# A change to a kernel

A Trainium2 kernel in Tile. Each change is traced through the code before it is run; then its result is given, and at the end why.

## The inputs

From the reference program:

~~~python
D_MODEL = 1024
BATCH = 1
SEQ = 2048
DEPTH = 1
ATTN_HEADS = 8
ATTN_KV_HEADS = 2
ATTN_HEAD_DIM = 64
WINDOW = 128
DN_HEADS = 4
DN_KEY_DIM = 128
DN_VALUE_DIM = 128
CONV_WIDTH = 4
CHUNK = 64
D_FF = 4 * D_MODEL
LN_EPS = 1e-5
RMS_EPS = 1e-6
DEEPNORM_ALPHA = (2 * DEPTH) ** 0.25
DEEPNORM_BETA = (8 * DEPTH) ** -0.25
ATTN_Q_W = ATTN_HEADS * ATTN_HEAD_DIM
ATTN_KV_W = ATTN_KV_HEADS * ATTN_HEAD_DIM
DN_QK_W = DN_HEADS * DN_KEY_DIM
DN_V_W = DN_HEADS * DN_VALUE_DIM
DN_CONV_W = 2 * DN_QK_W + DN_V_W
GATE_W = 2 * D_MODEL
SPLIT_POINTS = (
    ATTN_Q_W,
    ATTN_Q_W + ATTN_KV_W,
    ATTN_Q_W + 2 * ATTN_KV_W,
    ATTN_Q_W + 2 * ATTN_KV_W + DN_CONV_W,
    ATTN_Q_W + 2 * ATTN_KV_W + DN_CONV_W + DN_V_W,
    ATTN_Q_W + 2 * ATTN_KV_W + DN_CONV_W + DN_V_W + DN_HEADS,
    ATTN_Q_W + 2 * ATTN_KV_W + DN_CONV_W + DN_V_W + 2 * DN_HEADS,
)
IN_WIDTH = ATTN_Q_W + 2 * ATTN_KV_W + DN_CONV_W + DN_V_W + 2 * DN_HEADS + GATE_W
_drawn_inputs = setup_inputs
def setup_inputs(seed: int = 0) -> dict:
    key = jax.random.key(seed)
    ks = jax.random.split(key, 16)
    f32 = jnp.float32
    x = jax.random.normal(ks[0], (BATCH, SEQ, D_MODEL), f32)
    w_in = jax.random.normal(ks[1], (DEPTH, D_MODEL, IN_WIDTH), f32) * D_MODEL ** -0.5
    conv_w = jax.random.normal(ks[2], (DEPTH, CONV_WIDTH, DN_CONV_W), f32) * CONV_WIDTH ** -0.5
    attn_sinks = jax.random.normal(ks[3], (DEPTH, ATTN_HEADS), f32) * 0.5
    dn_a_log = jnp.log(jax.random.uniform(ks[4], (DEPTH, DN_HEADS), f32, 1.0, 16.0))
    dt = jnp.exp(jax.random.uniform(ks[5], (DEPTH, DN_HEADS), f32, float(np.log(1e-3)), float(np.log(1e-1))))
    dn_dt_bias = dt + jnp.log(-jnp.expm1(-dt))
    dn_norm_w = 1.0 + 0.02 * jax.random.normal(ks[6], (DEPTH, DN_VALUE_DIM), f32)
    w_attn_out = jax.random.normal(ks[7], (DEPTH, ATTN_Q_W, D_MODEL), f32) * ATTN_Q_W ** -0.5
    w_dn_out = jax.random.normal(ks[8], (DEPTH, DN_V_W, D_MODEL), f32) * DN_V_W ** -0.5
    w_out = jax.random.normal(ks[9], (DEPTH, D_MODEL, D_MODEL), f32) * (D_MODEL ** -0.5 * DEEPNORM_BETA)
    ln1_g = 1.0 + 0.02 * jax.random.normal(ks[10], (DEPTH, D_MODEL), f32)
    ln1_b = 0.02 * jax.random.normal(ks[11], (DEPTH, D_MODEL), f32)
    w_up = jax.random.normal(ks[12], (DEPTH, D_MODEL, D_FF), f32) * D_MODEL ** -0.5
    w_down = jax.random.normal(ks[13], (DEPTH, D_FF, D_MODEL), f32) * (D_FF ** -0.5 * DEEPNORM_BETA)
    ln2_g = 1.0 + 0.02 * jax.random.normal(ks[14], (DEPTH, D_MODEL), f32)
    ln2_b = 0.02 * jax.random.normal(ks[15], (DEPTH, D_MODEL), f32)
    return {"x": x, "w_in": w_in, "conv_w": conv_w, "attn_sinks": attn_sinks,
            "dn_a_log": dn_a_log, "dn_dt_bias": dn_dt_bias, "dn_norm_w": dn_norm_w,
            "w_attn_out": w_attn_out, "w_dn_out": w_dn_out, "w_out": w_out,
            "ln1_g": ln1_g, "ln1_b": ln1_b, "w_up": w_up, "w_down": w_down,
            "ln2_g": ln2_g, "ln2_b": ln2_b}
def setup_inputs(seed=0):
    import zlib
    import numpy as np
    out = dict(_drawn_inputs(seed))
    spreads = {}
    factors = {'attn_sinks': 200.0,
     'dn_a_log': 3.529,
     'dn_norm_w': 26.677,
     'ln1_g': 2.793,
     'ln1_b': 2.695,
     'ln2_g': 23.622,
     'ln2_b': 23.582,
     'w_attn_out': 5.894}
    for name, (base, spread) in spreads.items():
        noise = np.random.default_rng([zlib.crc32(name.encode()), seed]).standard_normal(out[name].shape)
        drawn = base * np.exp(spread * noise) if base else spread * noise
        out[name] = __import__('jax').numpy.asarray(drawn.astype(out[name].dtype))
    for name, factor in factors.items():
        out[name] = (out[name] * factor).astype(out[name].dtype)
    return out
~~~

## The kernel

This version passes the check below. Parts that the changes do not touch are left out, as marked.

~~~python
from contextlib import ExitStack, nullcontext
import concourse.bass as bass
import concourse.tile as tile
from concourse import mybir
from concourse._compat import with_exitstack
from concourse.masks import make_identity
F32 = mybir.dt.float32
F32R = mybir.dt.float32r
AF = mybir.ActivationFunctionType
ALU = mybir.AluOpType
PSUM = bass.MemoryType.PSUM
DRAM = bass.MemoryType.DRAM
P = 128
T = 2048
D = 1024
NK = D // P
TQ = 512
NQ = T // TQ
DFF = 4096
ALPHA = 2.0 ** 0.25
LN_EPS = 1e-5
EPS = 1e-6
NEG = -1e30
COL_AQ, COL_AK, COL_AV = 0, 512, 640
COL_DN, COL_DZ, COL_DB = 768, 2304, 2816
COL_GA, COL_GB = 2824, 3848
def bc(ap, n):
    return ap.unsqueeze(2).to_broadcast([ap.shape[0], ap.shape[1], n])
def bc_mid(ap, n):
    return ap.unsqueeze(1).to_broadcast([ap.shape[0], n, ap.shape[1]])
def flat(ap):
    return ap.rearrange("p a b -> p (a b)")
@with_exitstack
def hybrid_layer(ctx: ExitStack, tc: tile.TileContext, x, w_in, conv_w, sinks, a_log, dt_bias, norm_w,
                 w_attn, w_dn, w_out, ln1_g, ln1_b, w_up, w_down, ln2_g, ln2_b, out):
    nc = tc.nc
    V, A, G, PE = nc.vector, nc.scalar, nc.gpsimd, nc.tensor
    x = x[0]
    out = out[0]
    w_in, w_attn, w_dn, w_out, w_up, w_down = (w[0] for w in (w_in, w_attn, w_dn, w_out, w_up, w_down))
    uid = [0]
    def new(pool, shape, tag, bufs, dt=F32):
        uid[0] += 1
        name = f"{tag}_{uid[0]}"
        n = 1
        for s_ in shape[1:]:
            n *= s_
        if n < 64 and pool in tiny:
            pool = tiny[pool]
        if pool in offchip or n % 32 == 0:
            return pool.tile(shape, dt, tag=tag, name=name, bufs=bufs)
        t = pool.tile([shape[0], -(-n // 32) * 32], dt, tag=tag, name=name, bufs=bufs)[:, 0:n]
        if len(shape) == 2:
            return t
        names = "abc"[0:len(shape) - 1]
        return t.rearrange(f"p ({' '.join(names)}) -> p {' '.join(names)}", **dict(zip(names, shape[1:])))
    offchip = []
    tiny = {}
    dram = ctx.enter_context(tc.tile_pool(name="dram", bufs=1, space=DRAM))
# ... lines 60 to 62 left out
    tg_d = [new(dram, [P, 2 * NK, TQ], f"tg{q}", 1) for q in range(NQ)]
    x1_d = [new(dram, [P, D], f"x1{t}", 1) for t in range(T // P)]
    def pool(stack, name, **kw):
        p_ = stack.enter_context(tc.tile_pool(name=name, bufs=1, reuse_waits="tile", **kw))
        if kw:
            offchip.append(p_)
        return p_
# ... lines 70 to 74 left out
    WB = 2
    NG = 5
    H_EVAC, H_CONV, H_GRAM, H_BI = 6, 36, 12, 300
    H_INV, H_R, H_VN, H_ST = 11, 8, 8, 8
    H_S, H_T, H_O, H_A0, H_X = 24, 20, 10, 100, 3
    HP = 600
    BI = V
    ST = nc.gpsimd
    BO = nc.sync
    LO = V
# ... lines 85 to 87 left out
    def split(raw, hi, lo, lo_eng=None):
        A.activation(hi, raw, AF.Copy)
        (lo_eng or V).tensor_tensor(lo, raw, hi, ALU.subtract)
    wpools = [wpool]
    turn = [0]
    def raw_tile(shape):
        return new(wpools[turn[0] % len(wpools)], [P] + shape, "w", 3 * WB)
    def weights(src, shape, lo_eng=None, load=None):
        raw = raw_tile(shape)
        wp = wpools[turn[0] % len(wpools)]
        turn[0] += 1
        hi = new(wp, [P] + shape, "w", 3 * WB, F32R)
        lo = new(wp, [P] + shape, "w", 3 * WB, F32R)
        with tc.high_priority(offset=HP):
            if load is None:
                nc.sync.dma_start(raw, src)
            else:
                load(raw)
            split(raw, hi, lo, lo_eng)
        return hi, lo
    def acc_bank(shape=(P, TQ)):
        return new(pj, list(shape), "pj", 2)
    def rows(t0):
        return x[t0:t0 + P, :]
    def product(pp, wh, wl, xh, xl, nk, k0=0):
        n = 0
        for k in range(nk):
            for a, b in ((wh, xh), (wh, xl), (wl, xh)):
                PE.matmul(pp, lhsT=a[:, k0 + k, :], rhs=b[k // 4][:, k % 4, :], start=n == 0, stop=n == 3 * nk - 1)
                n += 1
    with ExitStack() as st:
# ... lines 119 to 127 left out
        def start(gen, wait=0):
            streams.append([gen, wait])
        def tick():
            for s_ in list(streams):
# ... lines 132 to 142 left out
        def drive(*fills):
            for fill in fills:
                for n in fill:
                    for _ in range(n):
                        tick()
        def drain():
            n = 0
            while streams:
                tick()
                n += 1
                assert n < 100000
# ... lines 154 to 173 left out
        def only(*gens):
            for gen in gens:
                for n in gen:
                    yield n
# ... lines 178 to 180 left out
        def load_db():
            nc.sync.dma_start(wdb_raw, w_in[:, COL_DB:COL_DB + 8].rearrange("(k p) c -> p k c", p=P))
            split(wdb_raw, wdb[:, :, 0:8], wdb[:, :, 8:16])
        def decay_half(dbp, xt_, kh):
            for k in range(4 * kh, 4 * kh + 4):
                for n in range(2):
                    PE.matmul(dbp, lhsT=wdb[:, k, :], rhs=xt_[n][kh][:, k % 4, :], start=k == 0 and n == 0, stop=k == 7 and n == 1)
                    yield 1
# ... lines 189 to 239 left out
        junk = new(sb, [P, P], "junk", 1)
        for q in range(NQ):
            xh, xl = xn
            done = {}
            def count(key):
                done[key] = done.get(key, 0) + 1
            def reached(key, n):
                return lambda: done.get(key, 0) >= n
# ... lines 248 to 268 left out
            def small(tag, bufs=1):
                return new(sb, [P, 4, 4], tag, bufs)
            def bank(shape=(P, 4, P)):
                return new(ps, list(shape), "d", 4)
            def t2(dt=F32):
                return new(sb, [P, 4, P], "t2", 6, dt)
# ... lines 275 to 278 left out
            def decay_proj():
                yield from decay_half(dbp0, (xh, xl), 1)
                start(decay(dbp0), 6)
                yield 1
# ... lines 283 to 342 left out
            def token_major(src):
                tp = bank()
                for c in range(4):
                    PE.transpose(tp[:, c, :], src[:, c, :], ident)
                return tp
            def key(h, which):
                dst = kq[:, h, :, which * P:which * P + P]
                def later():
                    tp = token_major(dst)
                    ssum = (ssk, ssq)[which]
                    for c in range(4):
                        A.activation(junk, tp[:, c, :], AF.Square, accum_out=ssum[:, c, h:h + 1])
                    if which == 0:
                        V.tensor_tensor(kd[:, :, h, :], tp, bc(kdec[:, :, h], P), ALU.mult)
                    count("qk")
                    return
                    yield
                def evac(pp):
                    conv((4, 0)[which] + h, dst, pp)
                    start(later(), H_CONV)
                return proj(COL_DN + ((4, 0)[which] + h) * P, evac, LO if which and h < 2 else G)
            def value(h):
                def later(vf):
                    tp = token_major(vf)
                    V.tensor_tensor(vs[:, :, h, :], tp, bc(vsc[:, :, h], P), ALU.mult)
                    count("v")
                    return
                    yield
                def evac(pp):
                    vf = new(sb, [P, 4, P], "vf", 1)
                    conv(8 + h, vf, pp)
                    start(later(vf), H_CONV)
                return proj(COL_DN + (8 + h) * P, evac, LO)
# ... lines 376 to 384 left out
                def halves(c, hp):
                    src = kq[:, 2 * hp:2 * hp + 2, c, :]
                    hi, lo = (t2(F32R).rearrange("p (h w) t -> p h (w t)", h=2) for _ in range(2))
                    split(src, hi, lo, V)
                    return hi, lo
# ... lines 390 to 458 left out
            def four(lhsT, rhs):
                r = bank()
                for h in range(4):
                    PE.matmul(r[:, h, :], lhsT=lhsT(h), rhs=rhs(h), start=True, stop=True)
                return r
# ... lines 464 to 505 left out
            def scan():
                nonlocal state
                yield reached("v", 4)
                for c in range(4):
# ... lines 510 to 531 left out
                    state = new(sb, [P, 4, P], "state", 2)
                    if s_old is not None:
                        for h in range(4):
                            V.scalar_tensor_tensor(state[:, h, :], s_old[:, h, :], egl[:, c, h:h + 1], sp[:, h, :], ALU.mult, ALU.add)
                    else:
                        V.tensor_copy(state, sp)
                    op = four(lambda h: at[:, c, h, :], lambda h: vn[:, h, :])
                    if s_old is not None:
                        V.tensor_tensor(o, op, o, ALU.add)
                    else:
                        V.tensor_copy(o, op)
                    sso = new(sb, [P, 4], "sso", 2)
                    for h in range(4):
                        A.activation(junk, o[:, h, :], AF.Square, accum_out=sso[:, h:h + 1])
                    V.scalar_tensor_tensor(sso, sso, 1.0 / P, eqc[:, c, :], ALU.mult, ALU.add)
                    ro = new(sb, [P, 4], "ro", 2)
# ... lines 548 to 553 left out
            def gate(h):
                def later(dz):
                    otp = bank()
                    for c in range(4):
                        PE.transpose(otp[:, c, :], vs[:, c, h, :], ident)
                    V.scalar_tensor_tensor(dz, flat(otp), nw[:, 0:1], dz, ALU.mult, ALU.mult)
                    ST.dma_start(yb_d[q][:, h, :], dz)
                    return
                    yield
                def evac(pp):
                    th = new(late, [P, TQ], "th", 1)
                    A.activation(th, pp, AF.Tanh, scale=0.5)
                    dz = new(late, [P, TQ], "dz", 2)
                    V.scalar_tensor_tensor(dz, th, 1.0, pp, ALU.add, ALU.mult)
                    start(later(dz), reached("on", 1))
                return proj(COL_DZ + h * P, evac)
            def merge_gate(m):
                def evac(pp):
                    tg = new(late, [P, TQ], "tg", 2)
                    A.activation(tg, pp, AF.Tanh, scale=0.5)
                    ST.dma_start(tg_d[q][:, m, :], tg)
                return proj(COL_GA + m * P, evac)
            def keys_evac(pp):
# ... lines 577 to 580 left out
                for j in range(2):
                    src = pp[64 * j:64 * j + 64, :]
                    own = slice(64 * j, 64 * j + 64)
                    oth = slice(64 - 64 * j, 128 - 64 * j)
                    A.activation(kh_all[own, j, P:], src, AF.Copy)
                    A.activation(kh_all[oth, j, P:], src, AF.Copy)
# ... lines 587 to 589 left out
                def later(vf):
                    vtp = new(ps, [P, 4, P], "at", 2)
                    for c in range(4):
                        PE.transpose(vtp[:, c, :], vf[:, c, :], ident)
                    for j in range(2):
                        src = vtp[:, :, 64 * j:64 * j + 64]
                        hi = v_all[:, 1:5, j, 64 * j:64 * j + 64]
                        A.activation(hi, src, AF.Copy)
                        V.tensor_tensor(v_all[:, 1:5, j, 64 - 64 * j:128 - 64 * j], src, hi, ALU.subtract)
                    count("av")
                    return
                    yield
# ... lines 602 to 605 left out
            def query(i):
                def evac(pp):
                    qs_ = new(sb, [P, 2, TQ], "qs", 4, F32R)
                    for hh in range(2):
                        own = slice(64 * hh, 64 * hh + 64)
                        oth = slice(64 - 64 * hh, 128 - 64 * hh)
                        A.activation(qs_[own, hh, :], pp[own, :], AF.Copy, scale=-0.125)
                        V.scalar_tensor_tensor(qs_[oth, hh, :], pp[own, :], -0.125, qs_[own, hh, :], ALU.mult, ALU.subtract)
                    qtiles[i] = qs_
                return proj(COL_AQ + i * P, evac)
            def attend(par):
                yield reached("av", 1)
                yield reached("gram", 1)
                yield (H_A0 if q < NQ - 1 else 20) + par * (H_S + H_T + H_O) // 2
                for i in range(4):
                    j = i // 2
                    yield lambda: i in qtiles
                    yield H_EVAC
                    qs_ = qtiles[i]
                    jr = slice(64 * j, 64 * j + 64)
                    jo = slice(64 - 64 * j, 128 - 64 * j)
                    for n in range(par, 4, 2):
                        qsl = slice(n * P, (n + 1) * P)
                        ksl = slice(n * P, n * P + 256)
                        sp = new(ps, [P, 2, 256], "at", 2)
                        for hh in range(2):
                            PE.matmul(sp[:, hh, :], lhsT=qs_[:, hh, qsl], rhs=kh_all[:, j, ksl], start=True, stop=False)
                            PE.matmul(sp[:, hh, :], lhsT=qs_[:, hh, qsl], rhs=kl_all[:, j, ksl], start=False, stop=True)
                        pr = new(sb, [P, 2, P + 1], "pr", 2)
                        G.tensor_copy(pr[:, :, P], nsink[:, 2 * i:2 * i + 2])
                        mx = new(sb, [P, 6], "mx", 2)
                        first = q == 0 and n == 0
                        A.activation(pr[:, :, 0:P], sp[:, :, P:], AF.Copy)
                        if first:
                            none = new(sb, [P, 2, P], "ot", 2)
                            G.memset(none, -NEG)
                        V.copy_predicated(pr[:, :, 0:P], later_key, none if first else sp[:, :, 0:P])
                        V.tensor_reduce(mx[:, 0:2], pr, mybir.AxisListType.X, ALU.min)
                        for hh in range(2):
# ... lines 645 to 655 left out
                        parts = [(own, n + 1)]
                        if not first:
                            prev = new(sb, [P, 2, 2, P], "ptl", 2, F32R)
                            G.affine_select(r4(prev), r4(own), [[0, 4], [-1, P]], ALU.is_gt, 0.0, 0, 1)
# ... lines 660 to 664 left out
                        for t, kb in parts:
                            for s_ in range(2):
                                PE.matmul(flat(op), lhsT=v_all[:, kb, j, :], rhs=flat(t[:, s_]), start=m == 0, stop=m == 2 * len(parts) - 1)
                                m += 1
                        ot = new(sb, [P, 2, P], "ot", 2)
# ... lines 670 to 674 left out
            def matrices():
                yield reached("decay", 1)
                yield from decay_matrices()
            def delta():
                yield reached("qk", 8)
                yield reached("dec", 4)
                yield 4
                yield from gram()
            first = key(0, 1)
            if q == 0:
                start(transpose_x(0, 1, xn), 3)
                for _ in range(12):
                    next(first)
                    tick()
                drain()
# ... lines 690 to 696 left out
            fills += [query(0), query(1)] + [value(h) for h in range(4)]
            mg = [merge_gate(m) for m in range(2 * NK)]
            fills += mg[0:NG] + [query(2), query(3)] + mg[NG:]
            fills += [gate(h) for h in range(4)]
            if q + 1 < NQ:
                xn = ([], [])
                drive(*fills[:-2])
                for f in fills[-2:]:
                    n = 0
                    while n < 12:
                        for _ in range(next(f)):
                            tick()
                        n += 1
# ... lines 710 to 712 left out
                drive(decay_half(dbp0, xn, 0))
            else:
                drive(*fills)
            drain()
# ... lines 717 to 720 left out
    lnpool = pool(ctx, "lnpool")
    lnt = pool(ctx, "lnt")
    offchip.append(lnt)
    wpools[:] = [wpool, wpool2]
    x1t_d = [new(dram, [P, 2, 2, 4, TQ], f"x1t{s}", 1) for s in range(2)]
    xsum_d = [new(dram, [P, 4, 4 * TQ], f"xsum{s}", 1) for s in range(2)]
    def slot(dt=F32R):
        t = new(wpools[turn[0] % 2], [P, 2, TQ], "w", 3 * WB, dt)
        turn[0] += 1
        return t
    def xslot(i, shape=(2, 4, TQ), dt=F32R):
        p_ = (xpool2, xpool2, xpool, xpool, xpool3, xpool3, xpool3)[i]
        return new(p_, [P] + list(shape), f"x{i}", 1, dt)
    rall = new(rpool, [P, 4, D], "r", 1)
    rn = [0]
    def row_tile():
        rn[0] += 1
        return rall[:, (rn[0] - 1) % 4, :]
    def layer_norm(*args, **kw):
        for _ in norm_steps(*args, **kw):
            pass
    def norm_steps(r, gt, bt_, mh, dst, stats=None, halves=False):
        if stats is None:
            stats = new(lnt, [P, 2, 6], "bn", 2)
            for i in range(2):
                V.bn_stats(stats[:, i, :], r[:, i * 512:(i + 1) * 512])
        mv = new(lnt, [P, 2], "mv", 2)
        V.bn_aggr(mv, stats.rearrange("p a b -> p (a b)"))
        rs = new(lnt, [P, 1], "rs", 2)
        V.tensor_scalar(rs, mv[:, 1:2], LN_EPS, None, ALU.add)
        G.tensor_tensor(rs, rs, mh, ALU.pow)
        yield
        parts = [slice(0, 512), slice(512, 1024)] if halves else [slice(0, D)]
        for c in parts:
            V.scalar_tensor_tensor(r[:, c], r[:, c], mv[:, 0:1], gt[:, c], ALU.subtract, ALU.mult)
        for c in parts:
            V.scalar_tensor_tensor(r[:, c], r[:, c], rs, bt_[:, c], ALU.mult, ALU.add)
            (nc.sync if halves else ST).dma_start(dst[:, c], r[:, c])
    def block_sums(t):
        G.tensor_tensor(t[:, 0], t[:, 1], t[:, 0], ALU.subtract)
        G.tensor_tensor(t[:, 1], t[:, 3], t[:, 1], ALU.subtract)
        yield
        G.tensor_tensor(t[:, 3], t[:, 3], t[:, 0], ALU.subtract)
        G.tensor_tensor(t[:, 2], t[:, 2], t[:, 3], ALU.subtract)
    def x_sums(s, tile_, n):
        for c in range(4 * TQ // n):
            cs = slice(c * n, c * n + n)
            t = tile_(c)
            G.dma_start(t, x1t_d[s].rearrange("p a b k t -> p (a b) (k t)")[:, :, cs])
            yield
            yield from block_sums(t)
            ST.dma_start(xsum_d[s][:, :, cs], t)
            yield
    SEVEN = (("A11", "B11", "X"), ("S1", "T1", "Z"), ("S2", "T2", "X"), ("A12", "B21", "Y"),
             ("S3", "T3", "X"), ("S4", "B22", "Z"), ("A22", "T4", "X"))
    LEFT = [a for a, _, _ in SEVEN]
    RIGHT = [b for _, b, _ in SEVEN]
    HOME = {"B11": 0, "T1": 1, "T2": 2, "T3": 3, "B21": 4, "B22": 5, "T4": 6}
    SUMS = {"T1": 0, "T3": 1, "T4": 2, "T2": 3}
    def x_source(s, name):
        if name in SUMS:
            return xsum_d[s][:, SUMS[name], :]
        return x1t_d[s][:, int(name[1]) - 1, int(name[2]) - 1].rearrange("p k t -> p (k t)")
    def x_half(s, i, hf, dst, raw):
        name = RIGHT[i]
        cs = slice(hf * D, hf * D + D)
        nc.sync.dma_start(raw, x_source(s, name)[:, cs])
        yield
        if hf == 0:
# ... lines 790 to 796 left out
    def x_operand(s, name, dst, raws, q, rest=0):
# ... lines 798 to 800 left out
        dst[name] = (hi, lo)
        parts = [(raw, slice(i * D, i * D + D)) for i, raw in enumerate(raws)]
        for raw, cs in parts:
            q.dma_start(raw, src[:, cs])
# ... lines 805 to 807 left out
        for raw, cs in parts:
            A.activation(hi[:, cs], raw, AF.Copy)
        yield
        for raw, cs in parts:
            V.tensor_tensor(lo[:, cs], raw, hi[:, cs], ALU.subtract)
    def run(steps):
        for _ in steps:
            pass
    xops = [{}, {}]
    norms = []
    gt = new(lnpool, [P, D], "lng", 1)
    bt_ = new(lnpool, [P, D], "lnb", 1)
    mh = new(lnt, [P, 24], "mh", 1)[:, 0:1]
    new(lnt, [P, 8], "pad", 1)
    with ExitStack() as st:
        sb = pool(st, "b_sb")
        ps = pool(st, "b_ps", space=PSUM)
        def prepare(q):
            ys = []
            for i, src in enumerate((ya_d[q], yb_d[q])):
                t = xslot(2 * (q % 2) + i)
                yh, yl = t[:, 0], t[:, 1]
                for hf in range(2):
                    hs = slice(2 * hf, 2 * hf + 2)
                    raw = stage[:, 2 * i + hf]
                    if q == 0:
                        with tc.high_priority(offset=HP):
                            loads.append(nc.sync.dma_start(raw, src[:, hs, :]))
                    else:
                        G.dma_start(raw, src[:, hs, :])
                    split(raw, yh[:, hs, :], yl[:, hs, :])
                ys.append((yh, yl))
            return ys
        stage = xslot(5, (4, 2, TQ), F32)
        turned = []
        loads = []
        ready = prepare(0)
        V.memset(mh, -0.5)
        tgs = xslot(4, (8, TQ), F32)
        tgn = 0
        def turn_rows(r, t):
            s, th, tb = t // 8, t // 4 % 2, t % 4
            for kh in range(2):
                ps_ = acc_bank((P, 4, P))
                for k in range(4):
                    PE.transpose(ps_[:, k, :], r[:, (kh * 4 + k) * P:(kh * 4 + k + 1) * P], ident)
                xt = new(sb, [P, 4, P], "xt", 2)
                A.activation(xt, ps_, AF.Copy)
                G.dma_start(x1t_d[s][:, kh, th, :, tb * P:tb * P + P], xt)
        for q in range(NQ):
            t0 = q * TQ
            ys = ready
            lastq = q == NQ - 1
            mgh = xslot(6, (NK, TQ))
            mgl = new(sb, [P, NK, TQ], "mgl", 1, F32R)
            if q == NQ - 1:
                sums = x_sums(0, lambda c: stage[:, 2 * (c % 2):2 * (c % 2) + 2].rearrange("p a b t -> p (a b) t"), TQ)
            for m in range(NK):
                gates = []
                for i in range(2):
                    th = tgs[:, tgn % 6, :]
                    tgn += 1
                    lastg = G.dma_start(th, tg_d[q][:, i * NK + m, :])
                    gates.append(th)
                if q == 0 and m == 6:
                    with tc.issue_after(lastg.ins):
                        G.dma_start(gt, ln1_g[0].partition_broadcast(P))
                        G.dma_start(bt_, ln1_b[0].partition_broadcast(P))
                if m > 0 and norms:
                    r, t = norms.pop(0)
                    layer_norm(r, gt, bt_, mh, x1_d[t])
                    turned.append((r, t, m + 3))
                if turned and turned[0][2] <= m:
                    turn_rows(*turned.pop(0)[:2])
                if m == 4 and not lastq:
                    with tc.issue_after(lastg.ins):
                        ready = prepare(q + 1)
                if lastq:
                    next(sums, None)
                    next(sums, None)
                ms = slice(m * P, (m + 1) * P)
                def load_y(raw):
                    wa = w_attn.rearrange("(j t d) c -> j d t c", j=2, t=4)
                    for j in range(2):
                        nc.sync.dma_start(raw[64 * j:64 * j + 64, 0:4, :], wa[j][:, :, ms])
                    nc.sync.dma_start(raw[:, 4:8, :], w_dn[:, ms].rearrange("(k p) c -> p k c", p=P))
                with (tc.issue_after(loads[-1].ins) if q == 0 and m >= 2 else nullcontext()):
                    wh, wl = weights(None, [NK, P], load=load_y)
                for i in range(2):
                    yh, yl = ys[i]
                    pp = new(ps, [P, TQ], "b", 6)
                    product(pp, wh, wl, [yh], [yl], 4, 4 * i)
                    V.scalar_tensor_tensor(gates[i], gates[i], 1.0, pp, ALU.add, ALU.mult)
                V.tensor_tensor(gates[0], gates[0], gates[1], ALU.add)
                A.activation(mgh[:, m, :], gates[0], AF.Copy, scale=0.5)
                V.scalar_tensor_tensor(mgl[:, m, :], gates[0], 0.5, mgh[:, m, :], ALU.mult, ALU.subtract)
            while turned:
                turn_rows(*turned.pop(0)[:2])
            early = iter(("B11", "T1", "T2", "T3", "B21")) if lastq else iter(())
            ne = 0
            if lastq:
                for _ in sums:
                    pass
            rt = []
            for tb in range(4):
                r = row_tile()
                with tc.issue_after(lastg.ins):
                    G.dma_start(r, rows(t0 + tb * P))
                rt.append(r)
            with tc.manual_schedule(engines={V.engine, A.engine}) if lastq else nullcontext():
                def out_weights(n):
                    ch, kk = divmod(n, 4)
                    cs = slice(ch * 512, ch * 512 + 512)
                    return weights(w_out[kk * 256:kk * 256 + 256, cs].rearrange("(k p) c -> p k c", p=P), [2, 512])
                ready_w = [out_weights(0), out_weights(1)]
                begun = []
                for ch in range(2):
                    cs = slice(ch * 512, ch * 512 + 512)
                    accs = [new(ps, [P, 512], "b", 6) for _ in range(4)]
                    for kk in range(4):
                        wh, wl = ready_w.pop(0)
                        if ch * 4 + kk + 2 < 8:
                            ready_w.append(out_weights(ch * 4 + kk + 2))
                        for steps in begun:
                            run(steps)
                        begun = []
                        name = next(early, None)
                        if name:
                            with tc.issue_after(lastg.ins):
                                begun.append(x_operand(0, name, xops[0], [flat(stage[:, 2 * (ne % 2) + i]) for i in range(2)], G))
                                next(begun[0])
                            ne += 1
                        for tb in range(4):
                            ts_ = slice(tb * P, tb * P + P)
                            for k in range(2):
                                kg = 2 * kk + k
                                for n, (a, b) in enumerate(((mgh, wh), (mgh, wl), (mgl, wh))):
                                    PE.matmul(accs[tb], lhsT=a[:, kg, ts_], rhs=b[:, k, :], start=kg == 0 and n == 0, stop=kg == 7 and n == 2)
                    for tb in range(4):
                        V.scalar_tensor_tensor(rt[tb][:, cs], rt[tb][:, cs], ALPHA, accs[tb], ALU.mult, ALU.add)
            for tb in range(4):
                norms.append((rt[tb], q * 4 + tb))
    NG = DFF // TQ
    NP = DFF // 256
# ... lines 952 to 956 left out
    def up_weights(p, dst):
        r = [slot(F32) for _ in range(2)]
        for i in range(2):
            c0 = p * 256 + i * P
            nc.sync.dma_start(r[i].rearrange("p a (k c) -> p (a k) c", c=P), w_up[:, c0:c0 + P].rearrange("(k p) c -> p k c", p=P))
        a11, a12, a21, a22 = r[0][:, 0, :], r[0][:, 1, :], r[1][:, 0, :], r[1][:, 1, :]
        raw = {}
        def hi(name, src):
            t = slot()
            dst[name] = (t[:, 0, :], t[:, 1, :])
            raw[name] = src
            A.activation(t[:, 0, :], src, AF.Copy)
        def lo(name):
            h, l = dst[name]
            V.tensor_tensor(l, raw[name], h, ALU.subtract)
# ... lines 972 to 999 left out
    BEFORE = 6
    def down_sums():
        jobs = [(g, k, slice(ch * 256, ch * 256 + 256)) for g in range(NG) for k in range(2) for ch in range(2)]
        def load(g, k, cs):
            t = row_tile().rearrange("p (n c) -> p n c", n=4)
            for i in range(2):
                src = w_down[g * TQ + k * 256 + i * P:g * TQ + k * 256 + i * P + P, :]
                G.dma_start(t[:, 2 * i:2 * i + 2, :], src.rearrange("p (j c) -> p j c", j=2)[:, :, cs])
            return t
        ready_t = None
        for i, (g, k, cs) in enumerate(jobs):
            t = ready_t or load(g, k, cs)
            yield
            steps = block_sums(t)
            next(steps)
            yield
            ready_t = load(*jobs[i + 1]) if BEFORE <= i < len(jobs) - 1 else None
            run(steps)
            ST.dma_start(wsum_d[g][:, :, k, cs], t)
            yield "turn" if i == BEFORE - 1 else None
    def late_rows(r0):
        xin = row_tile()
# ... lines 1022 to 1026 left out
        for kh in range(2):
# ... lines 1028 to 1032 left out
            yield
    def hidden(g, tq, dst):
        s, u = tq // 2, tq % 2
        def load(i):
            n = min(2, len(LEFT) - i)
            raw = slot(F32)
            nc.sync.dma_start(raw[:, 0:n], h_d[g][s][:, u, i:i + n].rearrange("p n k c -> p n (k c)"))
            return raw
        def hi(i):
            h, l = slot(), slot()
            for n in range(2):
                dst[LEFT[i + n]] = (h[:, n, :], l[:, n, :])
            A.activation(h, raw, AF.Copy)
            return h, l
        def lo(parts):
            V.tensor_tensor(parts[1], raw_, parts[0], ALU.subtract)
        raw = load(0)
        yield
        yield
        parts, raw_ = hi(0), raw
        raw = load(2)
        yield
        lo(parts)
        yield
        parts, raw_ = hi(2), raw
        raw = load(4)
        yield
        lo(parts)
        yield
        parts, raw_ = hi(4), raw
        raw = load(6)
        yield
        lo(parts)
# ... lines 1066 to 1074 left out
    def down_operand(g, i, dst, raw):
        name = RIGHT[i]
        o = dn[0] % 8
        dn[0] += 1
        while len(dx) <= o // 2:
            dx.append(xslot(len(dx), (2, 2, 2, TQ)))
        t = dx[o // 2][:, o % 2]
        dst[name] = (t[:, 0], t[:, 1])
        if name in SUMS:
            nc.sync.dma_start(raw, wsum_d[g][:, SUMS[name]])
        else:
            nc.sync.dma_start(raw, wd[g][int(name[1]) - 1][int(name[2]) - 1])
        yield
        yield
        A.activation(t[:, 0], raw, AF.Copy)
        yield
        V.tensor_tensor(t[:, 1], raw, t[:, 0], ALU.subtract)
        yield
    def side_work():
        rest = list(norms)
        for r, t in rest:
            steps = norm_steps(r, gt, bt_, mh, x1_d[t])
            next(steps)
            yield
            yield
            run(steps)
            yield
            yield
# ... lines 1103 to 1108 left out
    ENGINES = {e.engine for e in (V, A, G, nc.sync)}
    bops, hops = {}, {}
    ahead = []
    def go_on():
        for steps in list(ahead):
            if next(steps, ahead) is ahead:
                ahead.remove(steps)
    with ExitStack() as st:
        sb = pool(st, "u_sb")
        st.enter_context(tc.manual_schedule(engines=ENGINES))
        all_wops, loaded = [{}], []
        def load_up(n):
            all_wops.append({})
            loaded.append(up_weights(n % NP, all_wops[-1]))
            next(loaded[-1])
        run(up_weights(0, all_wops[0]))
        load_up(1)
        for name in ("B22", "T4"):
            ahead.append(x_operand(0, name, xops[0], [flat(slot(F32)) for _ in range(2)], nc.sync, 2))
        go_on()
        side = side_work()
        part = None
        halves, places = [], []
        BEGIN = [1, 2, 2, 3, 3, 4, 5, 5, 6, 7, 8, 9, 10, 11]
        def turn_half(at):
            h = at + 4
            if h == 0:
                assert part == "turn"
                places.extend([row_tile() for _ in range(4)] + [new(lnpool, [P, D], name, 1) for name in ("lng", "lnb")])
            halves.append(x_half(1, h // 2, h % 2, xops[1], places[h % 6]))
            next(halves[-1])
        after = []
        for s in range(2):
            xo = xops[s]
            for p in range(NP):
                wo = all_wops.pop(0)
                turn_over = s == 0 and p == NP - 1
                final = s == 1 and p == NP - 1
                banks = {b: new(fps, [P, TQ], b, 2) for b in "XYZ"}
                kept, h = {}, {}
                g, k2 = p // 2, p % 2
                def tile_c():
                    return new(sb, [P, TQ], "c", 11)
                def keep(name, bank):
                    kept[name] = tile_c()
                    A.activation(kept[name], bank, AF.Copy)
                def out_block(name, bank, other):
                    c = h[name] = tile_c()
                    if other is None:
                        A.activation(c, bank, AF.Relu)
                    else:
                        V.tensor_tensor(c, bank, kept[other], ALU.add)
                        A.activation(c, c, AF.Relu)
                    A.activation(c, c, AF.Square)
                def storing(g=g, s=s, k2=k2):
                    def store(name, t):
                        nc.sync.dma_start(h_d[g][s][:, :, LEFT.index(name), k2, :], t.rearrange("p (u c) -> p u c", u=2))
                    return store
                store = storing()
                def h_sums(h=h, store=store, eng=G if turn_over else V):
                    s1 = tile_c()
                    eng.tensor_tensor(s1, h["A21"], h["A22"], ALU.add)
# ... lines 1171 to 1180 left out
                    yield
                for n, (a, b, bank) in enumerate(SEVEN):
                    dst = banks[bank]
                    ah, al = wo[a]
                    if b not in xo:
                        go_on()
                    bh, bl = xo[b]
                    first = n in (0, 1, 3)
                    for k in range(4):
                        ks = slice(k * P, k * P + P)
                        xs = slice(k * TQ, k * TQ + TQ)
                        for m, (l, r) in enumerate(((ah, bh), (ah, bl), (al, bh))):
                            PE.matmul(dst, lhsT=l[:, ks], rhs=r[:, xs], start=first and k == 0 and m == 0,
                                      stop=k == 3 and m == 2, skip_group_check=not first)
                    for steps in after:
                        next(steps, None)
                    at = (s * NP + p - (NP - 1)) * 7 + n
                    for _ in range(BEGIN.count(at)):
                        ahead.append(halves.pop(0))
                    go_on()
                    if n == 0:
                        ahead.append(hidden(0, 0, hops) if final else loaded.pop(0))
                        if final:
                            next(ahead[-1])
                    if n == 6 and s * NP + p + 2 < 2 * NP:
                        load_up(s * NP + p + 2)
                    if n == 0:
# ... lines 1208 to 1213 left out
                        out_block("A11", dst, "P1")
                        store("A11", h["A11"])
                    elif n == 4:
                        out_block("A22", dst, "P5")
                        store("A22", h["A22"])
                    elif n == 5:
                        out_block("A21", dst, "U2")
                    else:
                        out_block("A12", dst, None)
                        store("A12", h["A12"])
                        after = [h_sums()]
                    if -4 <= at < 10:
                        turn_half(at)
                    if at >= 13 and not final:
                        next(side, None)
                        next(side, None)
                    elif part != "turn" and n < 6:
                        part = next(side)
                    if final:
                        if n == 0:
                            lnc = [new(lnpool, [P, D], "lng", 1), new(lnpool, [P, D], "lnb", 1)]
                        for i in {0: (0, 1), 3: (2, 3), 6: (4, 5)}.get(n, ()):
                            ahead.append(down_operand(0, i, bops, lnc[i % 2].rearrange("p (k c) -> p k c", k=2)))
                            next(ahead[-1])
                if final:
                    for steps in after:
                        run(steps)
        assert next(side, None) is None
    fstack.close()
    with ExitStack() as st:
        sb = pool(st, "d_sb")
        ps = pool(st, "d_ps", space=PSUM)
        st.enter_context(tc.manual_schedule(engines=ENGINES))
        acc = {}
        def tiles_of(tq):
            return [8 * (tq // 2) + 4 * half + 2 * (tq % 2) + j for half in range(2) for j in range(2)]
        def load_acc(tq):
            big = acc[tq] = xslot(3 + tq, (4, D), F32) if tq else new(rpool, [P, 4, D], "r", 1)
            for i, t in enumerate(tiles_of(tq)):
                (nc.sync if tq else G).dma_start(big[:, i, :], x1_d[t])
        touched = set()
        def add(tq, half, ch, bank):
            dst = acc[tq][:, 2 * half:2 * half + 2, ch * TQ:ch * TQ + TQ]
            V.scalar_tensor_tensor(dst, dst, 1.0 if (tq, half, ch) in touched else ALPHA, bank, ALU.mult, ALU.add)
            touched.add((tq, half, ch))
        def norm_out(r, t, end):
            junk = new(sb, [P, D], "dr", 5)
            st_ = new(lnt, [P, 4], "st", 4)
            A.activation(junk, r, AF.Copy, accum_out=st_[:, 0:1])
            yield
            V.tensor_scalar(st_[:, 1:2], st_[:, 0:1], -1.0 / D, None, ALU.mult)
            V.scalar_tensor_tensor(junk, r, st_[:, 1:2], gt, ALU.add, ALU.mult)
            A.activation(r, r, AF.Square, bias=st_[:, 1:2], accum_out=st_[:, 2:3])
            yield
            V.tensor_scalar(st_[:, 3:4], st_[:, 2:3], 1.0 / D, LN_EPS, ALU.mult, ALU.add)
            G.tensor_tensor(st_[:, 3:4], st_[:, 3:4], mh, ALU.pow)
            yield
            if end:
                V.scalar_tensor_tensor(r, junk, st_[:, 3:4], bt_, ALU.mult, ALU.add)
                nc.sync.dma_start(out[t * P:t * P + P, :], r)
                return
            A.activation(junk, junk, AF.Copy, scale=st_[:, 3:4])
            yield
            G.tensor_tensor(r, junk, bt_, ALU.add)
            ST.dma_start(out[t * P:t * P + P, :], r)
            yield
        load_acc(0)
        for g in range(NG):
            bo = bops
            bops = {}
            last = g == NG - 1
            if g == 2:
                gt = new(lnpool, [P, D], "lng", 1)
                nc.sync.dma_start(gt, ln2_g[0].partition_broadcast(P))
                bt_ = new(lnpool, [P, D], "lnb", 1)
                nc.sync.dma_start(bt_, ln2_b[0].partition_broadcast(P))
            for tq in range(4):
                ho = hops
                hops = {}
                end = last and tq == 3
                tl = tiles_of(tq)
                banks = {"X": new(ps, [P, 2, TQ], "X", 2), "Y": new(ps, [P, 2, TQ], "Y", 1), "Z": new(ps, [P, 2, TQ], "Z", 1)}
                stats = [new(lnt, [P, 2, 6], f"bl{j}", 1) for j in range(2)] if end else None
                for n, (a, b, bank) in enumerate(SEVEN):
                    if a not in ho or b not in bo:
                        go_on()
                    ah, al = ho[a]
                    bh, bl = bo[b]
                    first = n in (0, 1, 3)
                    dst = banks[bank]
                    for j in range(2):
                        for k in range(2):
                            ks = slice(k * 256 + j * P, k * 256 + j * P + P)
                            for m, (l, r) in enumerate(((ah, bh), (ah, bl), (al, bh))):
                                PE.matmul(dst[:, j], lhsT=l[:, ks], rhs=r[:, k], start=first and k == 0 and m == 0,
                                          stop=k == 1 and m == 2, skip_group_check=not first)
                    go_on()
                    if n == 0 and not end:
                        ahead.append(hidden(g + (tq + 1) // 4, (tq + 1) % 4, hops))
                        next(ahead[-1])
                    add(tq, *((0, 0), (1, 1), (0, 1), (0, 0), (1, 1), (0, 1), (1, 0))[n], dst)
                    if g == 0 and tq < 3 and n == 1:
                        load_acc(tq + 1)
                    if last and n == 5:
                        ahead += [norm_out(acc[tq][:, j, :], tl[j], end) for j in range(2)]
                    if end and n == 4:
                        for j in range(2):
                            V.bn_stats(stats[j][:, 1, :], acc[tq][:, 2 + j, TQ:])
                    if last and n == 6:
                        for j in range(2):
                            r, t = acc[tq][:, 2 + j, :], tl[2 + j]
                            if end:
                                V.bn_stats(stats[j][:, 0, :], r[:, 0:TQ])
                                ahead.append(norm_steps(r, gt, bt_, mh, out[t * P:t * P + P, :], stats[j], True))
                            else:
                                ahead.append(norm_out(r, t, end))
                    if g == 0 and tq == 0 and n == 0:
                        ahead.append(down_operand(0, 6, bo, new(sb, [P, 2, TQ], "dr", 5)))
                        next(ahead[-1])
                    if not last:
                        i = 0 if (tq, n) == (1, 3) else n + 1 if tq == 3 and n < 6 else None
                        if i is not None:
                            ahead.append(down_operand(g + 1, i, bops, new(sb, [P, 2, TQ], "dr", 5)))
                            next(ahead[-1])
        while ahead:
            go_on()
_INS = ["x", "w_in", "conv_w", "attn_sinks", "dn_a_log", "dn_dt_bias", "dn_norm_w", "w_attn_out", "w_dn_out", "w_out",
        "ln1_g", "ln1_b", "w_up", "w_down", "ln2_g", "ln2_b"]
_OUTS = [((1, 2048, 1024), "float32")]
def kernel(**inputs):
    import numpy as _np
    import concourse.bacc as _bacc
    import concourse.tile as _tile
    from concourse import mybir as _mybir
    from concourse.bass_utils import run_bass_kernel_spmd as _run
    nc = _bacc.Bacc("TRN2", target_bir_lowering=False, num_devices=1)
    arrays, args = {}, []
    for name in _INS:
        a = _np.ascontiguousarray(inputs[name])
        arrays[f"in_{name}_dram"] = a
        args.append(nc.dram_tensor(f"in_{name}_dram", a.shape, _mybir.dt.from_np(a.dtype), kind="ExternalInput").ap())
    for i, (shape, dtype) in enumerate(_OUTS):
        dt = _mybir.dt.from_np(_np.dtype(dtype))
        args.append(nc.dram_tensor(f"out_{i}_dram", shape, dt, kind="ExternalOutput").ap())
    with _tile.TileContext(nc) as tc:
        hybrid_layer(tc, *args)
    r = _run(nc, [arrays], core_ids=[0])
    got = tuple(r.results[0][f"out_{i}_dram"] for i in range(len(_OUTS)))
    return got[0]
~~~

## The check

Each version is built for the chip and then run in the instruction-level simulator with its race detector on. The run must end, and the outputs must be finite and agree with the reference within bounds. A version can fail by a data race, a semaphore race, a deadlock, NaN or inf, wrong values, a read of memory that it has not written, or a refusal by the build. The simulator fills memory that was never written with NaN and refuses most reads of bytes that still belong to an earlier tile. Tile gives a tile its slot at its first write; tiles of one tag take their slots in the order in which the code first writes them, while other ready work may be reordered; a deadlock over slots is found when the kernel is built.

## Change 1, to the kernel above

~~~diff
--- before.py
+++ after.py
@@ -854,6 +854,15 @@
                 xt = new(sb, [P, 4, P], "xt", 2)
                 A.activation(xt, ps_, AF.Copy)
                 G.dma_start(x1t_d[s][:, kh, th, :, tb * P:tb * P + P], xt)
+        def y_weights(m):
+            ms = slice(m * P, (m + 1) * P)
+            def load_y(raw):
+                wa = w_attn.rearrange("(j t d) c -> j d t c", j=2, t=4)
+                for j in range(2):
+                    nc.sync.dma_start(raw[64 * j:64 * j + 64, 0:4, :], wa[j][:, :, ms])
+                loads.append(nc.sync.dma_start(raw[:, 4:8, :], w_dn[:, ms].rearrange("(k p) c -> p k c", p=P)))
+            with (tc.issue_after(loads[-1].ins) if len(loads) < 20 else nullcontext()):
+                return weights(None, [NK, P], load=load_y)
         for q in range(NQ):
             t0 = q * TQ
             ys = ready
@@ -867,8 +876,14 @@
                 for i in range(2):
                     th = tgs[:, tgn % 6, :]
                     tgn += 1
-                    lastg = G.dma_start(th, tg_d[q][:, i * NK + m, :])
+                    if q > 0 or m > 2:
+                        lastg = G.dma_start(th, tg_d[q][:, i * NK + m, :])
                     gates.append(th)
+                wy = y_weights(m) if q == 0 else None
+                if q == 0 and m < 3:
+                    with tc.issue_after(loads[-1].ins):
+                        for i, th in enumerate(gates):
+                            loads.append(nc.sync.dma_start(th, tg_d[q][:, i * NK + m, :]))
                 if q == 0 and m == 6:
                     with tc.issue_after(lastg.ins):
                         G.dma_start(gt, ln1_g[0].partition_broadcast(P))
@@ -885,14 +900,7 @@
                 if lastq:
                     next(sums, None)
                     next(sums, None)
-                ms = slice(m * P, (m + 1) * P)
-                def load_y(raw):
-                    wa = w_attn.rearrange("(j t d) c -> j d t c", j=2, t=4)
-                    for j in range(2):
-                        nc.sync.dma_start(raw[64 * j:64 * j + 64, 0:4, :], wa[j][:, :, ms])
-                    nc.sync.dma_start(raw[:, 4:8, :], w_dn[:, ms].rearrange("(k p) c -> p k c", p=P))
-                with (tc.issue_after(loads[-1].ins) if q == 0 and m >= 2 else nullcontext()):
-                    wh, wl = weights(None, [NK, P], load=load_y)
+                wh, wl = wy or y_weights(m)
                 for i in range(2):
                     yh, yl = ys[i]
                     pp = new(ps, [P, TQ], "b", 6)
@@ -1256,7 +1264,7 @@
             dst = acc[tq][:, 2 * half:2 * half + 2, ch * TQ:ch * TQ + TQ]
             V.scalar_tensor_tensor(dst, dst, 1.0 if (tq, half, ch) in touched else ALPHA, bank, ALU.mult, ALU.add)
             touched.add((tq, half, ch))
-        def norm_out(r, t, end):
+        def norm_out(r, t):
             junk = new(sb, [P, D], "dr", 5)
             st_ = new(lnt, [P, 4], "st", 4)
             A.activation(junk, r, AF.Copy, accum_out=st_[:, 0:1])
@@ -1268,15 +1276,12 @@
             V.tensor_scalar(st_[:, 3:4], st_[:, 2:3], 1.0 / D, LN_EPS, ALU.mult, ALU.add)
             G.tensor_tensor(st_[:, 3:4], st_[:, 3:4], mh, ALU.pow)
             yield
-            if end:
-                V.scalar_tensor_tensor(r, junk, st_[:, 3:4], bt_, ALU.mult, ALU.add)
-                nc.sync.dma_start(out[t * P:t * P + P, :], r)
-                return
             A.activation(junk, junk, AF.Copy, scale=st_[:, 3:4])
             yield
             G.tensor_tensor(r, junk, bt_, ALU.add)
             ST.dma_start(out[t * P:t * P + P, :], r)
             yield
+        norms_ = []
         load_acc(0)
         for g in range(NG):
             bo = bops
@@ -1293,7 +1298,7 @@
                 end = last and tq == 3
                 tl = tiles_of(tq)
                 banks = {"X": new(ps, [P, 2, TQ], "X", 2), "Y": new(ps, [P, 2, TQ], "Y", 1), "Z": new(ps, [P, 2, TQ], "Z", 1)}
-                stats = [new(lnt, [P, 2, 6], f"bl{j}", 1) for j in range(2)] if end else None
+                stats = [new(lnt, [P, 2, 6], f"bl{j}", 1) for j in range(4)] if end else None
                 for n, (a, b, bank) in enumerate(SEVEN):
                     if a not in ho or b not in bo:
                         go_on()
@@ -1314,19 +1319,18 @@
                     add(tq, *((0, 0), (1, 1), (0, 1), (0, 0), (1, 1), (0, 1), (1, 0))[n], dst)
                     if g == 0 and tq < 3 and n == 1:
                         load_acc(tq + 1)
-                    if last and n == 5:
-                        ahead += [norm_out(acc[tq][:, j, :], tl[j], end) for j in range(2)]
-                    if end and n == 4:
+                    rows_ = [acc[tq][:, j, :] for j in range(4)]
+                    if last and not end and n >= 5:
+                        ahead += [norm_out(rows_[2 * (n - 5) + j], tl[2 * (n - 5) + j]) for j in range(2)]
+                    if end and n >= 3:
                         for j in range(2):
-                            V.bn_stats(stats[j][:, 1, :], acc[tq][:, 2 + j, TQ:])
-                    if last and n == 6:
-                        for j in range(2):
-                            r, t = acc[tq][:, 2 + j, :], tl[2 + j]
-                            if end:
-                                V.bn_stats(stats[j][:, 0, :], r[:, 0:TQ])
-                                ahead.append(norm_steps(r, gt, bt_, mh, out[t * P:t * P + P, :], stats[j], True))
-                            else:
-                                ahead.append(norm_out(r, t, end))
+                            half, ch = ((0, 0), (1, 1), (0, 1), (1, 0))[n - 3]
+                            V.bn_stats(stats[2 * half + j][:, ch, :], rows_[2 * half + j][:, ch * TQ:ch * TQ + TQ])
+                    if end and n >= 5:
+                        for j in range(2 * (n - 5), 2 * (n - 5) + 2):
+                            t = tl[j]
+                            norms_.append(norm_steps(rows_[j], gt, bt_, mh, out[t * P:t * P + P, :], stats[j], True))
+                            next(norms_[-1])
                     if g == 0 and tq == 0 and n == 0:
                         ahead.append(down_operand(0, 6, bo, new(sb, [P, 2, TQ], "dr", 5)))
                         next(ahead[-1])
@@ -1335,8 +1339,9 @@
                         if i is not None:
                             ahead.append(down_operand(g + 1, i, bops, new(sb, [P, 2, TQ], "dr", 5)))
                             next(ahead[-1])
-        while ahead:
-            go_on()
+        assert not ahead
+        for steps in norms_:
+            run(steps)
 _INS = ["x", "w_in", "conv_w", "attn_sinks", "dn_a_log", "dn_dt_bias", "dn_norm_w", "w_attn_out", "w_dn_out", "w_out",
         "ln1_g", "ln1_b", "w_up", "w_down", "ln2_g", "ln2_b"]
 _OUTS = [((1, 2048, 1024), "float32")]
~~~

### Trace

1. Hunks in order.
- Hunk 1: new `y_weights(m)`; the `w_dn` load is appended to `loads`; `tc.issue_after(loads[-1].ins)` applies while `len(loads) < 20`. Tag "w" (6 slots), Sync queue.
- Hunk 2: gate loads for q=0, m<3 move from the GpSimd queue to Sync; for q=0 `y_weights` is traced before the norm block. Touches `tgs`, `lastg`, `loads`.
- Hunk 3: `wh, wl = wy or y_weights(m)`.
- Hunks 4, 5: `norm_out` loses `end`; new list `norms_`.
- Hunk 6: `stats` grows from 2 to 4 tiles `bl0..bl3` in `lnt`.
- Hunk 7: at the end tile all four rows use `bn_stats` and `norm_steps`; tags "mv" and "rs", 2 slots each.
- Hunk 8: `while ahead` becomes `assert not ahead`, then `run(steps)` over `norms_`.

2. Is `lastg` bound before use? At q=0 it is first assigned at m=3. Its first use is `if m == 4 and not lastq: with tc.issue_after(lastg.ins)`, then m=6. Bound in time.

3. Ordering chain on Sync. `prepare(0)` leaves 4 entries in `loads`. m=0: 5, then 7 after the gates; m=1: 10; m=2: 13; m=3..7: 14 to 18; q=1 m=0: 19; m=1: 20; afterwards no edge. Every edge points to an earlier traced DMA. The weights of m=2 need "w" slots released by the matmuls of m=0; those need stage loads and a "b" PSUM slot, both earlier in the chain. The gates of m=0 are issued before the weights of m=1, so nothing in the chain waits on a later entry. At q=1 m=0 the edge is to the `w_dn` load of q=0 m=7, long past.

4. Gate data. m=0,1,2 write `tgs` rows 0..5 with `tg_d[0][:, i*8+m, :]`, the same sources as before. `enumerate(gates)` rebinds `i` and `th` only; later loops rebind `i`. m=3 writes rows 0, 1 from GpSimd after the readers of m=0, an ordinary dependency inside one tile. An fp32 to fp32 copy needs no cast, so Sync is a legal queue.

5. Statistics at the end tile. `add` visits (half, ch): n=0 (0,0), 1 (1,1), 2 (0,1), 3 (0,0), 4 (1,1), 5 (0,1), 6 (1,0). The last add of each block is at n=3, 4, 5, 6, matching `((0, 0), (1, 1), (0, 1), (1, 0))[n - 3]`, and `bn_stats` is traced after `add`. At n=5 rows 0, 1 have ch 0 (n=3) and ch 1 (n=5); at n=6 rows 2, 3 have ch 1 (n=4) and ch 0 (n=6). Each `stats[j]` is fully written before `bn_aggr`. Two more tiles of 48 bytes per partition are small growth.

6. Does `assert not ahead` hold? `norm_out` has 5 yields, so it needs 6 `go_on` calls to be removed. For g=7, tq=2, rows 0, 1 are appended at n=5 after that step's `go_on`, rows 2, 3 at n=6. Rows 0, 1 get tq=2 n=6, then tq=3 n=0..4: removed at n=4. Rows 2, 3 get tq=3 n=0..5: removed at n=5. `hidden(7, 3)` is appended at tq=2 n=0 with one `next`; then 6 calls in tq=2 and at least 7 in tq=3, 14 in all. The printed part has 7 yields; lines 1066 to 1074 are left out, so its exact length cannot be counted. No `down_operand` is added when `last`. The printed generators are all empty by the end.

7. The removed `while ahead` loop carried the second halves of the end norms two at a time. Now each `norm_steps` is advanced once, to its `yield`, and finished only after the loops. Before the yield:
`mv = new(lnt, [P, 2], "mv", 2)`, `V.bn_aggr(mv, ...)`, `rs = new(lnt, [P, 1], "rs", 2)`, `V.tensor_scalar(rs, mv[:, 1:2], ...)`, `G.tensor_tensor(rs, rs, mh, ALU.pow)`.
After it: `V.scalar_tensor_tensor(r[:, c], r[:, c], mv[:, 0:1], ...)` and `V.scalar_tensor_tensor(r[:, c], r[:, c], rs, ...)`.
`lnt` is in `offchip`, so `pool.tile` receives `bufs=2` as written.

8. Trace order on VectorE at g=7, tq=3:
- n=5: add, bn_stats rows 0, 1, bn_aggr mv0 (slot A), rs0, bn_aggr mv1 (slot B), rs1.
- n=6: add, bn_stats rows 2, 3, bn_aggr mv2, rs2, bn_aggr mv3, rs3.
- after the loops: the last readers of mv0 and rs0, then those of rows 1, 2, 3.
Four "mv" tiles and four "rs" tiles are live in trace order against two slots each. In the passing version the end tile started two `norm_steps` only (rows 0, 1 used tag "st", 4 slots), so two slots sufficed.

9. Can the third tile get a slot? mv2 takes a slot at its first write, `bn_aggr` on VectorE. That needs the release of mv0, which follows mv0's last reader, `scalar_tensor_tensor` on row 0, also on VectorE and traced later. In data terms that reader depends only on mv0, `gt` and row 0, so a freely reordering scheduler could run it ahead of `bn_aggr` for mv2. The block, however, is entered under `st.enter_context(tc.manual_schedule(engines=ENGINES))` with `ENGINES = {e.engine for e in (V, A, G, nc.sync)}`, and the new `for steps in norms_: run(steps)` sits inside that same `with ExitStack()`. The name, and the hand interleaving with `go_on` that only these blocks use, indicate the listed engines keep trace order. The Trainium skill, page "PSUM — Partial Sum Buffer", states that the VectorE queue is strict FIFO. With that order, `bn_aggr(mv2)` stands ahead of mv0's last reader on one queue and waits for the release that reader would give. The same cycle holds for rs2 against rs0. No printed line breaks it.

10. Remaining places. `norm_out` for tq=0..2 keeps indices `tl[0..1]` at n=5 and `tl[2..3]` at n=6, and the same "dr" and "st" use as before. At the end tile the two "dr" `junk` tiles of rows 0, 1 are gone, which lowers pressure. Output rows `out[t*128:(t+1)*128]` are each written once, in two column halves from Sync.

11. Weighing. The merge-phase changes and the statistics indices close. The assert could fire only through the unprinted tail of `hidden`, and the count of 14 makes that unlikely; all instructions are traced before scheduling, so it would come first if it fired. The slot cycle on "mv" and "rs" follows on every schedule that keeps VectorE in trace order, and would be found when the kernel is built. The version would pass only if the manual schedule still let the row-0 reader move ahead of `bn_aggr(mv2)`. The forecast is a deadlock over slots.

Verdict before the run: it deadlocks (chance of passing: 14 in 100).

### Result

The version deadlocked.

~~~text
DeadlockException: Deadlock detected!
Tile mv_3898_23876 (needed by I-23877, InstBNStatsAggregate from kernel.py::748) is waiting for a slot of tag 'mv' of pool 'lnt' (bufs=2); all of that tag's slots are held by mv_3894_23851, mv_3896_23856.
If the tiles on a line above must be live at the same time, raise bufs= for their tag or give some of them another tag.
  line 1363, in kernel: with _tile.TileContext(nc) as tc:
~~~

## Trying a fix

Steps 8 and 9 found it: `mv_3898_23876`, first written by `InstBNStatsAggregate` I-23877, is the third end row's tile, and `mv_3894_23851` and `mv_3896_23856` hold both slots. Tag "rs" has the same shortage. Four live pairs fit the existing four "st" slots, without another tile.

~~~diff
--- before.py
+++ after.py
@@ -745,7 +745,8 @@
             for i in range(2):
                 V.bn_stats(stats[:, i, :], r[:, i * 512:(i + 1) * 512])
-        mv = new(lnt, [P, 2], "mv", 2)
+        both = new(lnt, [P, 4], "st", 4) if halves else None
+        mv = both[:, 0:2] if halves else new(lnt, [P, 2], "mv", 2)
         V.bn_aggr(mv, stats.rearrange("p a b -> p (a b)"))
-        rs = new(lnt, [P, 1], "rs", 2)
+        rs = both[:, 2:3] if halves else new(lnt, [P, 1], "rs", 2)
         V.tensor_scalar(rs, mv[:, 1:2], LN_EPS, None, ALU.add)
         G.tensor_tensor(rs, rs, mh, ALU.pow)
~~~

The four end rows take four "st" slots. The readers of the previous four are traced by n=3 and n=4 of the last tile, before the first new write at n=5, so no wait points forward. Columns 0:2 and 2:3 are disjoint, and the patch adds no slots. The remaining risk is a fault hidden behind the deadlock, such as a race in the merge phase. Passing is likely. Chance of passing: 87 in 100.

The patched version passed the check.

The run confirms that four "st" slots hold the end rows' four pairs, for the check only, as the patched version was not run on a chip. The patch cures the fault and undoes none of the change. The end rows now wait for the tq=2 rows' last "st" readers, traced earlier. No run tested the merge-phase hunks alone or the "rs" shortage apart from "mv".

## Why change 1 failed

The deciding rule comes from the message: tiles of one tag that must be live at the same time cannot outnumber its `bufs`. That the row-0 reader did not move ahead of the waiting `bn_aggr` fits `tc.manual_schedule(engines=ENGINES)` keeping VectorE in written order. In the first kernel only rows 2, 3 of the end tile started `norm_steps`; rows 0, 1 went through `norm_out` and tag "st".

On a chip. The build stops while the instructions are being ordered, so no program exists and nothing reaches a chip.

The trace in hindsight. Step 3 was wrong in one sentence that did not affect the result: after `wpools[:] = [wpool, wpool2]`, `weights` alternates between two pools with six "w" slots each and takes three tiles a call, so m=0 and m=2 fit together in one pool and m=4 is the first to need slots that m=0 held. In step 10, the two column halves from Sync hold for the four end rows only; `norm_out` stores the other rows whole through `ST`. Steps 7 to 9 decided it. Step 9 rested on a guess about `manual_schedule`; the deadlock bears it out for "mv". Step 6 rested on left-out lines of `hidden`; the build reached scheduling, so `assert not ahead` held. The `rs` cycle of step 9 is not in the message and was not run apart from that of "mv"; the patched version gives the end rows' `rs` columns of the same "st" tiles, so it has neither.

To carry over. When a change defers the second half of generators that allocate a tile before their `yield`, count how many are started and unfinished at once against that tag's `bufs`. Inside `manual_schedule`, check whether the last use that frees the slot is written after the new tile's first write on the same listed engine, or waits for work that is.
